# A change to a kernel

A Trainium2 kernel in raw Bass. Each change is traced through the code before it is run; then its result is given, and at the end why.

## The inputs

From the reference program:

~~~python
D_MODEL = 1024
BATCH = 1
SEQ = 256
DEPTH = 2
HEAD_DIM = 64
GLA_HEADS = 4
GLA_WIDTH = GLA_HEADS * HEAD_DIM
GLA_GATE_RANK = 16
GLA_TAU = 16.0
GLA_CHUNK = 64
RWKV_HEADS = 4
RWKV_WIDTH = RWKV_HEADS * HEAD_DIM
RWKV_DECAY_RANK = 64
RWKV_ICLR_RANK = 64
RWKV_VRES_RANK = 32
RWKV_GATE_RANK = 160
RWKV_GN_EPS = 64e-5
NSA_HEADS = 8
NSA_KV_HEADS = 2
NSA_WIDTH = NSA_HEADS * HEAD_DIM
NSA_KV_WIDTH = NSA_KV_HEADS * HEAD_DIM
NSA_CMP_BLOCK = 32
NSA_CMP_STRIDE = 16
NSA_CMP_HIDDEN = 256
NSA_SEL_BLOCK = 64
NSA_N_SELECT = 16
NSA_WINDOW = 512
NSA_SEL_QCHUNK = 32
NSA_WIN_QBLOCK = 128
ROPE_THETA = 10000.0
FFN_HIDDEN = ((8 * D_MODEL + 3 * 256 - 1) // (3 * 256)) * 256
DEEPNORM_ALPHA = (2 * DEPTH) ** 0.25
DEEPNORM_BETA = (8 * DEPTH) ** -0.25
LN_EPS = 1e-5
MASK_NEG = -1e30
GLA_COLS = (GLA_WIDTH, GLA_WIDTH, GLA_WIDTH, GLA_WIDTH, GLA_GATE_RANK)
RWKV_COLS = (RWKV_WIDTH, RWKV_WIDTH, RWKV_WIDTH,
             RWKV_DECAY_RANK, RWKV_ICLR_RANK, RWKV_GATE_RANK)
def setup_inputs(seed=0):
    out = dict(first_inputs(seed))
    for name, value in second_inputs(seed + 1).items():
        if name != "x":
            out[name + "_2"] = value
    return out
def setup_inputs(seed=0):
    import zlib
    import numpy as np
    out = dict(_drawn_inputs(seed))
    spreads = {}
    factors = {'gla_b_a': 3.488,
     'gla_ln_w': 3.44,
     'gla_ln_b': 5.336,
     'rwkv_w2': 3.671,
     'rwkv_a0': 4.145,
     'rwkv_v0': 4.907,
     'rwkv_k_k': 3.708,
     'rwkv_k_a': 3.529,
     'rwkv_ln_w': 2.919,
     'rwkv_ln_b': 4.886,
     'nsa_pos_k': 38.733,
     'nsa_pos_v': 8.0,
     'b_rg_a_2': 24.587,
     'b_rg_x_2': 6.806,
     'sinks_2': 6.31,
     'b_router_2': 3.296,
     'b_gu_2': 8.0,
     'b_down_2': 8.0}
    for name, (base, spread) in spreads.items():
        noise = np.random.default_rng([zlib.crc32(name.encode()), seed]).standard_normal(out[name].shape)
        drawn = base * np.exp(spread * noise) if base else spread * noise
        out[name] = jnp.asarray(drawn.astype(out[name].dtype))
    for name, factor in factors.items():
        out[name] = (out[name] * factor).astype(out[name].dtype)
    return out
~~~

## The kernel

This version passes the check below. Parts that the changes do not touch are left out, as marked.

~~~python
from contextlib import ExitStack
import numpy as np
import concourse.bass as bass
from concourse import mybir
F32 = mybir.dt.float32
I32 = mybir.dt.int32
ALU = mybir.AluOpType
ACT = mybir.ActivationFunctionType
AX = mybir.AxisListType
P = 128
T = 256
NT = T // P
D = 1024
KT = D // P
DEPTH = 2
HD = 64
# ... lines 17 to 23 left out
QC = 32
NQC = T // QC
# ... lines 26 to 33 left out
GELU_C, GELU_K = 0.7978845608028654, 0.044715
SLOT = 4096
RING = 4
S_IN, S_CMP, S_WO, S_GU, S_DN = 0, 7, 9, 11, 22
LAYER_SLOTS = 28
# ... lines 39 to 48 left out
def layout(fields):
    at, offsets = 0, {}
    for name, width in fields:
# ... lines 52 to 93 left out
    seen = 16 * np.arange(15)[None, None, :] + 31 <= pos
# ... lines 95 to 100 left out
def program(nc, dram):
    ctx = ExitStack()
    with ctx:
# ... lines 104 to 106 left out
        def S(name):
            if name not in sems:
                sems[name] = ctx.enter_context(nc.semaphore(name))
            return sems[name]
        ring = sb("ring", [P, RING, SLOT])
        X = sb("X", [P, NT, D])
        XT = sb("XT", [P, KT, T])
        OT = XT
# ... lines 115 to 121 left out
        SA = sb("SA", [P, 5120])
        SB = sb("SB", [P, 14336])
        SM = sb("SM", [P, 176])
        ps = ctx.enter_context(nc.psum_tensor("ps", [P, 8, 512], F32))
        ITI = SA[:, 5056:5056 + 8 + NITEM].bitcast(I32)
# ... lines 127 to 134 left out
        def view(region, at, shape):
            n = int(np.prod(shape))
            v = region[:, at:at + n]
            if len(shape) == 2:
                v = v.rearrange("p (a b) -> p a b", a=shape[0])
            elif len(shape) == 3:
                v = v.rearrange("p (a b c) -> p a b c", a=shape[0], b=shape[1])
            elif len(shape) == 4:
# ... lines 143 to 146 left out
        ident = cst("ident")
        LNW, LNB = view(SB, 0, [D]), view(SB, D, [D])
        SQ = view(SB, 2 * D, [D])
        arrived = [S(f"slot_arrived{b}") for b in range(RING)]
        def slot(i):
            return ring[:, i % RING, :]
        def need_slot(eng, i):
            eng.wait_ge(arrived[i % RING], 16 * (i // RING + 1))
        def released(i):
            if i < S_ADA:
                l, s = divmod(i, LAYER_SLOTS)
# ... lines 158 to 164 stand in the diff
                    return "ffn_ready", 11 * l + s - S_GU + 1
                return "down_ready", 6 * l + s - S_DN + 1
            if i < S_IN2:
# ... lines 168 to 180 left out
        def stream(sp, i):
# ... lines 182 to 184 left out
            sp.dma_start(slot(i), dram["stream"][i]).then_inc(arrived[i % RING], 16)
        def layer_params(sp, l):
            if l:
                for done in ("gla_out", "rw_out", "nsa_out"):
# ... lines 189 to 199 left out
        def first_sp(sp):
            sp.dma_start(X[:], dram["x"].rearrange("(t p) d -> p t d", p=P)).then_inc(S("x_loaded"), 16)
            sp.dma_start(CST[:], dram["const"]).then_inc(S("const_loaded"), 16)
            for l in range(DEPTH):
                for s in range(LAYER_SLOTS):
                    stream(sp, l * LAYER_SLOTS + s)
# ... lines 206 to 209 left out
                    if s == S_GU + 8:
                        norm_params(sp, 2 * l + 1)
                        if l + 1 < DEPTH:
# ... lines 213 to 262 left out
        def project_act(act, l, groups):
            for g in groups:
# ... lines 265 to 273 left out
                nc.scalar.activation(to, ps[:, proj_bank(g), 0:n], ACT.Copy,
                                     scale=HD ** -0.5 if g == 0 else 1.0).then_inc(S("proj_evac"), 1)
# ... lines 276 to 305 left out
        def head_norm_act(act, n):
            act.wait_ge(S("head_var"), n + 1)
            nc.scalar.activation(SM[:, 16:24], SM[:, 8:16], ACT.Sqrt).then_inc(S("head_std"), 1)
# ... lines 309 to 318 left out
        def gla_scores_pe(pe, l, tc):
            pe.wait_ge(S("gla_k"), NQC * l + tc + 1)
            if tc == 0:
                pe.wait_ge(S("proj_evac"), 15 * l + 13)
            for h in range(4):
                c, pb = h // 2, HD * (h % 2)
                for st in range(tc * QC // P + 1):
                    at = tc * QC if st == 0 else T + tc * QC - P
# ... lines 327 to 329 left out
        def gla_out_pe(pe, l):
            pe.wait_ge(S("gla_st"), 3 * (l + 1))
            pe.wait_ge(S("proj_evac"), 15 * (l + 1))
            pe.wait_ge(S("rw_init"), l + 1)
            for t in range(NT):
                for h in range(4):
                    for s in range(t + 1):
                        at = t * P if s == 0 else T
                        m = pe.matmul(ps[:, 4, (4 * t + h) * HD:(4 * t + h + 1) * HD], G_ST[:, h, at:at + P],
                                      TOK[:, s, h * HD:(h + 1) * HD], start=s == 0, stop=s == t)
            m.then_inc(S("gla_o"), 1)
        def back_pe(pe, n, XC, b):
            pe.wait_ge(S("head_out"), n + 1)
            X2 = XC.rearrange("p (t c) -> p t c", t=NT)
            for c in range(2):
                for t in range(NT):
                    m = pe.transpose(ps[:, b, c * T + t * P:c * T + (t + 1) * P], X2[:, t, c * P:(c + 1) * P], ident)
            m.then_inc(S("back_ps"), 1)
        def gla_decay_act(act, l, L):
            act.wait_ge(S("gla_zb"), l + 1)
            L(nc.scalar.activation(G_T0, G_T1, ACT.Abs))
            L(nc.scalar.activation(G_T0, G_T0, ACT.Exp, scale=-1.0))
# ... lines 352 to 355 left out
        def gla_key_act(act, l, tc):
            if tc >= 2:
                act.wait_ge(S("gla_k"), NQC * l + tc - 1)
            w, ref = (tc * QC // P + 1) * P, tc * QC + QC // 2 - 1
            for c in range(2):
                nc.scalar.activation(G_EK[tc % 2][:, c, 0:w], G_LB[:, c, 0:w], ACT.Exp, scale=-1.0,
                                     bias=G_LB[:, c, ref:ref + 1]).then_inc(S("gla_ek"), 1)
        def gla_decay_dve(v, l, I, L):
# ... lines 364 to 378 left out
            nc.vector.tensor_tensor(t14, lb4, lb4[:, :, QC // 2 - 1:QC // 2].broadcast_to([P, 2 * NQC, QC]),
# ... lines 380 to 384 left out
        def gla_key_dve(v, l, tc):
            v.wait_ge(S("gla_ek"), 2 * NQC * l + 2 * tc + 2)
            if tc >= 2:
                v.wait_ge(S("gla_sc"), NQC * l + tc - 1)
            w = (tc * QC // P + 1) * P
            nc.vector.scalar_tensor_tensor(out=G_KH[tc % 2][:, :, 0:w], in0=G_EK[tc % 2][:, :, 0:w], scalar=EXP_CAP,
                                           in1=HT[:, T_GK:T_GK + 2, 0:w], op0=ALU.min, op1=ALU.mult).then_inc(S("gla_k"), 1)
        def gla_mask_dve(v, l):
            v.wait_ge(S("gla_sc"), NQC * (l + 1))
            incl = cst("pairs")[:, P:2 * P].unsqueeze(1).broadcast_to([P, 4, P])
            nc.vector.tensor_tensor(G_ST[:, :, 0:P], ps[:, 0:4, 0:P], incl, ALU.mult).then_inc(S("gla_st"), 1)
            nc.vector.tensor_copy(G_ST[:, :, P:T], ps[:, 0:4, P:T]).then_inc(S("gla_st"), 1)
            nc.vector.tensor_tensor(G_ST[:, :, T:T + P], ps[:, 0:4, T:T + P], incl, ALU.mult).then_inc(S("gla_st"), 1)
        G_XC, G_SQ, G_SG = view(SA, 1536, [512]), view(SA, 2048, [512]), view(SA, 512, [512])
        def gla_norm_dve(v, l, I, L):
            v.wait_ge(S("gla_o"), l + 1)
            head_norm_dve(v, I, L, ps[:, 4, :].rearrange("p (a b) -> p a b", b=HD), LN_EPS, 0, 2 * l, G_XC, G_SQ)
            v.wait_ge(S("gla_sg"), l + 1)
# ... lines 403 to 413 stand in the diff
        E1, E2, E3 = (view(SB, 6144 + 512 * i, [2, T]) for i in range(3))
        DM, DM1 = view(SB, 4096, [2, T]), view(SB, 4608, [2, T])
        LW, AA, KK = (view(SB, 8192 + 512 * i, [2, T]) for i in range(3))
        XU, US = view(SB, 8704, [256]), view(SB, 8960, [256])
        RK = view(SB, 9216, [2, T])
        AR = view(SB, 9728, [2, 2, 2, P])
        BT, KTL = view(SB, 10752, [2, T]), view(SB, 11264, [2, T])
        SV = view(SB, 11776, [2, T])
        BK = view(SB, 11776, [2, 256])
        VT, GT = view(SB, 12288, [2, 256]), view(SB, 12800, [2, 256])
        S0 = view(SB, 13440, [2, 2, HD])
        LC = view(SB, 13440, [2, T])
        SCL = SM[:, 40:42]
        R_XC, R_SQ = view(SB, 9728, [512]), view(SB, 10240, [512])
        def rwkv_ranks_act(act, l, I):
            act.wait_ge(S("mixed"), l + 1)
            I(nc.scalar.activation(HT[0:64, T_WA, :], HT[0:64, T_WA, :], ACT.Tanh))
# ... lines 431 to 448 left out
        def rwkv_gates_act(act, l, I):
# ... lines 450 to 455 left out
            nc.scalar.activation(GT, ps[:, 5, :].rearrange("p (t c) -> p t c", t=NT), ACT.Copy).then_inc(S("rw_gates"), 1)
# ... lines 457 to 516 left out
        def rwkv_values_act(act, l):
            act.wait_ge(S("rw_vt_ps"), l + 1)
            nc.scalar.activation(VT, ps[:, 7, :].rearrange("p (t c) -> p t c", t=NT), ACT.Copy).then_inc(S("rw_vt"), 1)
# ... lines 520 to 531 left out
        def rwkv_pairs_pe(pe, l, u):
            j, h = divmod(u, 4)
            c, pb = h // 2, HD * (h % 2)
            if u >= 2:
                pe.wait_ge(S("rw_mm"), 8 * l + u - 1)
# ... lines 537 to 541 left out
        def rwkv_bk_act(act, l):
            act.wait_ge(S("rw_bk_ps"), l + 1)
            nc.scalar.activation(BK, ps[:, 7, :].rearrange("p (t c) -> p t c", t=2), ACT.Copy).then_inc(S("rw_bk"), 1)
        def rwkv_init_dve(v, l, I, L):
            v.wait_ge(S("rw_bonus"), l + 1)
            I(nc.vector.memset(S0, 0.0))
            L(nc.vector.tensor_copy(SM[:, 32:40], ps[:, 4, 0:8]))
            idb = ident.unsqueeze(1).broadcast_to([P, 8, P])
            I(nc.vector.tensor_copy(TM, idb))
            nc.vector.tensor_copy(TT, idb).then_inc(S("rw_init"), 1)
        def rwkv_mask_dve(v, l, u):
            v.wait_ge(S("rw_pairs"), 8 * l + u + 1)
            nc.vector.tensor_tensor(MM[:, u, :, :].rearrange("p a s -> p (a s)"), ps[:, 5 + u % 2, :], cst("pairs"),
                                    ALU.mult).then_inc(S("rw_mm"), 1)
        def inverse_level_dve(v, l, s):
            n, us = s // 2, slice(4 * (s % 2), 4 * (s % 2) + 4)
            if s >= 2:
                v.wait_ge(S("rw_z_ps"), 14 * l + s - 1)
            lev = cst("levels")[:, n * P:(n + 1) * P].unsqueeze(1).broadcast_to([P, 4, P])
            nc.vector.tensor_tensor(MK[:, us, :], MM[:, us, 0, :], lev, ALU.mult).then_inc(S("rw_mk"), 1)
        def inverse_update_dve(v, l, s):
            us = slice(4 * (s % 2), 4 * (s % 2) + 4)
            v.wait_ge(S("rw_dt"), 14 * l + s + 1)
            if s >= 2:
                v.wait_ge(S("rw_tm"), 28 * l + 2 * s - 2)
            for to, b in ((TM, 6), (TT, 7)):
                nc.vector.tensor_tensor(to[:, us, :], to[:, us, :], ps[:, b, :].rearrange("p (u s) -> p u s", u=4),
                                        ALU.add).then_inc(S("rw_tm"), 1)
        def inverse_product_pe(pe, l, s):
            if s == 0:
                pe.wait_ge(S("rw_init"), l + 1)
# ... lines 573 to 582 left out
        def inverse_update_pe(pe, l, s):
# ... lines 584 to 593 left out
        def inverse_product_act(act, l, s):
            act.wait_ge(S("rw_z_ps"), 14 * l + s + 1)
            if s >= 2:
                act.wait_ge(S("rw_dt"), 14 * l + s - 1)
            g = 4 * (s % 2)
            nc.scalar.activation(ZM[:, g:g + 4, :].rearrange("p u s -> p (u s)"), ps[:, 5, :], ACT.Copy).then_inc(S("rw_zc"), 1)
        def chunk_removed_pe(pe, l, j):
# ... lines 601 to 612 left out
        def chunk_solve_pe(pe, l, j):
            pe.wait_ge(S("rw_x"), 2 * l + j + 1)
            for h in range(4):
                m = pe.matmul(ps[:, 6, 256 + h * HD:256 + (h + 1) * HD], TT[:, 4 * j + h, :], XU[:, h * HD:(h + 1) * HD],
                              start=True, stop=True)
            m.then_inc(S("rw_u_ps"), 1)
        def chunk_out_pe(pe, l, j):
# ... lines 620 to 639 left out
        def chunk_removed_dve(v, l, j):
            v.wait_ge(S("rw_x_ps"), 2 * l + j + 1)
            if j:
                v.wait_ge(S("rw_x"), 2 * l + j)
            nc.vector.tensor_copy(XU, ps[:, 6, 0:256]).then_inc(S("rw_x"), 1)
        def chunk_solve_dve(v, l, j):
            v.wait_ge(S("rw_u_ps"), 2 * l + j + 1)
            if j:
                v.wait_ge(S("rw_y"), 2 * l + 1)
            nc.vector.tensor_copy(US, ps[:, 6, 256:512]).then_inc(S("rw_u"), 1)
        def chunk_state_dve(v, l, I):
            v.wait_ge(S("rw_s_ps"), l + 1)
            for h in range(4):
                c, rows = h // 2, slice(HD * (h % 2), HD * (h % 2) + HD)
                ins = nc.vector.tensor_scalar(S0[rows, c, h % 2, :], ps[rows, 5, c * HD:(c + 1) * HD],
                                              SCL[rows, c:c + 1], None, ALU.mult)
                if h < 3:
                    I(ins)
            ins.then_inc(S("rw_s"), 1)
        def rwkv_norm_dve(v, l, I, L):
            v.wait_ge(S("rw_y"), 2 * (l + 1))
            head_norm_dve(v, I, L, ps[:, 7, :].rearrange("p (a b) -> p a b", b=HD), RWKV_EPS, 2, 2 * l + 1, R_XC, R_SQ)
            bonus = SM[:, 32:40].unsqueeze(2).broadcast_to([P, 8, HD])
            L(nc.vector.tensor_tensor(R_SQ.rearrange("p (a b) -> p a b", b=HD),
                                      VT.rearrange("p t (h b) -> p (t h) b", b=HD), bonus, ALU.mult))
# ... lines 665 to 674 stand in the diff
            pe.wait_ge(S("proj_evac"), 15 * (l + 1))
            pe.wait_ge(S("gla_st"), 3 * (l + 1))
            for j in range(7):
                m = pe.matmul(ps[:, j // 2, (j % 2) * T:(j % 2 + 1) * T], cst("rot"), HT[:, T_KC + j, :], start=True, stop=True)
            m.then_inc(S("rope_ps"), 1)
        def rope_dve(v, l, I, L):
            v.wait_ge(S("rope_ps"), l + 1)
            x = HT[:, T_KC:T_KC + 7, :]
            cos, sin = (cst(n).unsqueeze(1).broadcast_to([P, 7, T]) for n in ("cos", "sin"))
            turned = bank(0, 4)[:, 0:7 * T].rearrange("p (j t) -> p j t", t=T)
            I(nc.vector.tensor_tensor(turned, turned, sin, ALU.mult))
            L(nc.vector.tensor_tensor(x, x, cos, ALU.mult))
            nc.vector.tensor_tensor(x, x, turned, ALU.add).then_inc(S("rope"), 1)
            v.wait_ge(S("rope"), l + 1)
        def cmp_pool(pool, l):
# ... lines 690 to 695 stand in the diff
                    src = HT[rows, tile, :].rearrange("p (c j w) -> p w j c", j=8, w=2)
                    pos = par(emb)[rows, :].rearrange("p (j w) -> p w j", w=2)
                    for w in range(2):
                        for half in range(2):
                            ins = nc.gpsimd.tensor_tensor(
                                N_FL[i][HD * w:HD * (w + 1), 8 * half:8 * half + 8, 15 * g:15 * g + 15],
# ... lines 702 to 733 stand in the diff
            L(nc.vector.tensor_scalar(y, y, GELU_K, 1.0, ALU.mult, ALU.add))
            nc.vector.tensor_tensor(y, y, x, ALU.mult).then_inc(S("tanh_in"), 1)
            v.wait_ge(S("tanh"), n + 1)
# ... lines 737 to 761 stand in the diff
            return 1 if kind == 0 else t + 1
        def tiles_before(n):
            return sum(key_tiles(m) for m in range(n))
        def width(kind, t):
            return 15 if kind == 0 else P * (t + 1)
        def attention_keys(kind, g):
            rows = slice(HD * g, HD * (g + 1))
            if kind == 0:
                return N_KC[rows, :]
            return HT[rows, {1: T_KS, 2: T_KW, 3: 4}[kind], :]
        def attention_values(kind, g, k):
            if kind == 0:
                return N_VC[0:15, g, :]
            if kind == 3:
                return V2[:, k, HD * g:HD * (g + 1)]
            return NV[:, k, (kind - 1) * P + HD * g:(kind - 1) * P + HD * (g + 1)]
        def attention_scores_pe(pe, n):
            kind, t, g = UNITS[n]
            w, q0 = width(kind, t), 0 if kind == 3 else T_Q
            pe.wait_ge(S("att_raw"), n)
            rows = slice(HD * g, HD * (g + 1))
            for j in range(4):
# ... lines 784 to 800 stand in the diff
                    m = pe.matmul(ps[HD * g:HD * (g + 1), 3 + t, j * P:(j + 1) * P], attention_values(kind, g, k),
                                  N_PT[0:kw, x % 4, j * P:(j + 1) * P], start=first and j == 0, stop=True, skip_group_check=True)
                m.then_inc(S("att_pv"), 1)
        def attention_exp_act(act, n):
            kind, t, g = UNITS[n]
            w = width(kind, t)
            act.wait_ge(S("att_max"), n + 1)
            if kind == 3:
                nc.scalar.activation(RG[:, n % 2, :], RG[:, n % 2, :], ACT.Exp).then_inc(S("att_sink"), 1)
            for j in range(4):
                nc.scalar.activation(N_P[:, n % 2, j, 0:w], N_P[:, n % 2, j, 0:w], ACT.Exp, scale=HD ** -0.5,
                                     bias=MX[:, n % 2, j:j + 1], accum_out=RS[:, n % 2, j:j + 1]).then_inc(S("att_exp"), 1)
        def attention_out_act(act, n):
            kind, t, g = UNITS[n]
            kw = min(width(kind, t), P)
            for k in range(key_tiles(n)):
                x = tiles_before(n) + k
# ... lines 818 to 824 stand in the diff
            v.wait_ge(S("att_scores"), n + 1)
            if n >= 2:
                v.wait_ge(S("att_t_ps"), tiles_before(n - 1))
            raw = bank(0, 2)[:, 0:4 * w].rearrange("p (j k) -> p j k", j=4)
            if kind == 0:
                mask = cst("cmp_add")[:, 15 * t:15 * t + 15].unsqueeze(1).broadcast_to([P, 4, 15])
                nc.vector.tensor_tensor(to[:, :, 0:15], raw, mask, ALU.add).then_inc(S("att_raw"), 1)
            else:
                if t and kind == 3:
                    prev = cst("prev_add").unsqueeze(1).broadcast_to([P, 4, P])
                    I(nc.vector.tensor_tensor(to[:, :, 0:P], raw[:, :, 0:P], prev, ALU.add))
                elif t:
# ... lines 837 to 841 left out
            if kind == 3:
# ... lines 843 to 849 left out
        def attention_scale_dve(v, n, L):
            kind, t, g = UNITS[n]
            w, rs, rg = width(kind, t), RS[:, n % 2, :], RG[:, n % 2, :]
            v.wait_ge(S("att_exp"), 4 * (n + 1))
            if kind == 3:
                v.wait_ge(S("att_sink"), n - NU * DEPTH + 1)
                L(nc.vector.tensor_tensor(rs, rs, rg, ALU.add))
            L(nc.vector.reciprocal(rg, rs))
            if kind != 3:
                gate = N_GT[:, t, :].rearrange("p (i b) -> p i b", b=3)[:, 4 * g:4 * g + 4, kind]
                L(nc.vector.tensor_tensor(rg, rg, gate, ALU.mult))
            if kind == 0:
                L(nc.vector.tensor_scalar(rg, rg, cst("cmp_any")[:, t:t + 1], None, ALU.mult))
            to = N_P[:, n % 2, :, 0:w]
            nc.vector.tensor_tensor(to, to, rg.unsqueeze(2).broadcast_to([P, 4, w]), ALU.mult).then_inc(S("att_p"), 1)
        def attention_merge_dve(v, n, I):
            v.wait_ge(S("att_pv"), tiles_before(n))
            for t in range(NT):
                ins = nc.vector.tensor_copy(OT[:, 4 if n <= NU * DEPTH else 0:8 if n <= NU * DEPTH else 4, t * P:(t + 1) * P],
                                            ps[:, 3 + t, :].rearrange("p (j q) -> p j q", j=4))
                if t == 0:
                    I(ins)
            ins.then_inc(S("nsa_out"), 1)
        def mix_out_pe(pe, l):
            for done in ("gla_out", "rw_out", "nsa_out"):
# ... lines 875 to 949 left out
        MOD = view(SB, 4096, [6, D])
# ... lines 951 to 958 left out
        def second_sp(sp):
            for done in ("gla_out", "rw_out", "nsa_out"):
                sp.wait_ge(S(done), DEPTH)
# ... lines 962 to 964 left out
            for i in range(S_ADA, S_MOE):
                stream(sp, i)
                if i == S_ADA + 2 * RING:
                    sp.wait_ge(S("x_ready"), 2 * DEPTH)
# ... lines 969 to 1005 left out
        def modulated_dve(v, n, I, L):
            v.wait_ge(S("gain_loaded"), 32)
            scale, shift = MOD[:, 3 * n + 1, :], MOD[:, 3 * n, :]
# ... lines 1009 to 1037 left out
        def project2_act(act):
            for g in range(8):
# ... lines 1040 to 1046 left out
                nc.scalar.activation(to, src, ACT.Copy).then_inc(S("proj2_evac"), 1)
        LSL = SM[:, 100:104]
        def lru_act(act, I, L):
# ... lines 1050 to 1061 left out
            nc.scalar.activation(RA, RA, ACT.Tanh, scale=-1.0).then_inc(S("lru_decay"), 1)
            act.wait_ge(S("mult2"), 1)
            nc.scalar.activation(RA, RA, ACT.Sqrt).then_inc(S("lru_mult"), 1)
            act.wait_ge(S("tanh_in"), DEPTH + 1)
            nc.scalar.activation(RI, RA, ACT.Tanh, scale=GELU_C).then_inc(S("tanh"), 1)
# ... lines 1067 to 1073 left out
        def lru_dve(v, I, L):
# ... lines 1075 to 1111 left out
            v.wait_ge(S("gelu"), DEPTH + 1)
            nc.vector.tensor_tensor(OT[:, 4:8, :], XC2, RI, ALU.mult).then_inc(S("lru_out"), 1)
        def merge_dve(v, I, L):
            attention_merge_dve(v, len(UNITS), I)
            v.wait_ge(S("nsa_out"), DEPTH + 1)
            v.wait_ge(S("lru_out"), 1)
            nc.vector.tensor_tensor(SQM, OT[:], OT[:], ALU.mult).then_inc(S("merge_sq"), 1)
# ... lines 1119 to 1140 left out
            v.wait_ge(S("x_ready"), 2 * DEPTH + 1)
# ... lines 1142 to 1173 left out
        def router_pe(pe):
            pe.wait_ge(S("xt_ready"), 4 * 6)
            pe.wait_ge(S("x_ready"), 2 * DEPTH + 1)
# ... lines 1177 to 1291 left out
        def moe_pe(pe):
# ... lines 1293 to 1340 left out
            for t in range(1):
                pe.transpose(ps[:, 0, 0:P], ident, ident).then_inc(S("moe_done"), 1)
        def moe_act(act):
            with act.Fori(0, moe_pairs(act)) as it:
                for q in range(2):
                    if q == 0:
                        act.wait_ge(S("moe_xe_ps"), it + 1)
                        for g in range(2):
                            nc.scalar.activation(XE[:, 4 * g:4 * g + 4, :].rearrange("p k s -> p (k s)"), ps[:, 2 + g, :],
                                                 ACT.Copy).then_inc(S("moe_xe"), 1)
                    act.wait_ge(S("moe_g"), it * 2 + q + 1)
                    nc.scalar.activation(ES, EG, ACT.Sigmoid, scale=SWIGLU_ALPHA).then_inc(S("moe_sig"), 1)
                    act.wait_ge(S("moe_ht_ps"), it * 2 + q + 1)
                    nc.scalar.activation(EHT.rearrange("p f s -> p (f s)"), ps[:, 2, :], ACT.Copy).then_inc(S("moe_ht"), 1)
                    act.wait_ge(S("moe_pt_ps"), it * 2 + q + 1)
                    act.wait_ge(S("moe_sc"), it * 2 + q + 1)
                    nc.scalar.activation(EPT, ps[:, 2, 0:T], ACT.Copy).then_inc(S("moe_pt"), 1)
# ... lines 1358 to 1394 left out
        def final_dve(v, I, L):
# ... lines 1396 to 1402 left out
            v.wait_ge(S("x_ready"), 2 * DEPTH + 2)
            rms_dve(v, 2, L)
            v.wait_ge(S("gain_loaded"), 48)
# ... lines 1406 to 1433 stand in the diff
            first_sp(sp)
            second_sp(sp)
            moe_sp(sp)
# ... lines 1437 to 1440 left out
        def _(pool):
            for l in range(DEPTH):
                cmp_pool(pool, l)
        @block.tensor
        def _(pe):
            pe.wait_ge(S("const_loaded"), 16)
            for l in range(DEPTH):
# ... lines 1448 to 1450 left out
                rwkv_ranks_pe(pe, l)
                project_pe(pe, l, (5,))
# ... lines 1453 to 1489 stand in the diff
            modulation_pe(pe)
            transpose_x_pe(pe, 4, HF, ("h_ready", 1))
# ... lines 1492 to 1494 left out
            pe.wait_ge(S("proj2_evac"), 8)
            attention_scores_pe(pe, NU * DEPTH)
# ... lines 1497 to 1502 stand in the diff
            router_pe(pe)
            moe_pe(pe)
        @block.scalar
        def _(act):
            I, L = link(act, "act_step")
            act.wait_ge(S("const_loaded"), 16)
            for l in range(DEPTH):
# ... lines 1510 to 1516 left out
                gla_query_act(act, l)
                project_act(act, l, (11, 12))
# ... lines 1519 to 1541 stand in the diff
            rms_act(act, 0, ("x_ready", 2 * DEPTH))
            project2_act(act)
            lru_act(act, I, L)
            attention_exp_act(act, NU * DEPTH)
            for n in range(NU * DEPTH, len(UNITS)):
                if n + 1 < len(UNITS):
                    attention_exp_act(act, n + 1)
                attention_out_act(act, n)
            merge_act(act)
            rms_act(act, 1, ("x_ready", 2 * DEPTH + 1))
            router_act(act)
            moe_act(act)
            rms_act(act, 2, ("x_ready", 2 * DEPTH + 2))
        @block.vector
        def _(v):
            I, L = link(v, "dve_step")
            v.wait_ge(S("const_loaded"), 16)
            for l in range(DEPTH):
                transpose_x_dve(v, 2 * l)
                mix_dve(v, l, I, L)
# ... lines 1562 to 1608 stand in the diff
                transpose_x_dve(v, 2 * l + 1)
                ffn_dve(v, l)
                layer_norm_dve(v, 2 * l + 1, 4, ("down_ready", 6 * (l + 1)), I, L)
# ... lines 1612 to 1615 left out
            attention_scores_dve(v, NU * DEPTH, I, L)
            for n in range(NU * DEPTH, len(UNITS)):
                if n + 1 < len(UNITS):
                    attention_scores_dve(v, n + 1, I, L)
                attention_scale_dve(v, n, L)
# ... lines 1621 to 1626 left out
def slots_of(w, cols):
    k, n = w.shape
    return w.reshape(k // P, P, n // cols, cols).transpose(2, 1, 0, 3).reshape(n // cols, P, SLOT)
def channels(v):
    return np.asarray(v).reshape(-1, P).T
def lay_out(a):
# ... lines 1633 to 1637 left out
    layer = np.zeros((DEPTH, P, LAYER_COLS), f)
    head_norm = np.zeros((DEPTH, 4 * 256), f)
    def put(to, fields, name, value, rows=slice(0, P), at=0):
        x = fields[name][0] + at
        to[rows, x:x + value.shape[1]] = value
    for l in range(DEPTH):
# ... lines 1644 to 1649 left out
        cols = np.concatenate([gla[:, 0:512], rw[:, 0:512], rw[:, 512:768], rw[:, 768:896], rw[:, 896:1024], misc,
                               kv[1], kv[0], kv[2], kv[4], nsa[:, qperm][:, 0:512],
                               kv[3], kv[5], nsa[:, 1280:1304], zero(104), gla[:, 512:1024]], 1)
        s = l * LAYER_SLOTS
        stream[s:s + 7] = slots_of(cols, 512)
        for i, name in enumerate(("nsa_wk1", "nsa_wv1")):
            stream[s + S_CMP + i] = a[name][l].reshape(16, P, 256).transpose(1, 0, 2).reshape(P, SLOT)
# ... lines 1657 to 1690 left out
    cols = np.concatenate([w[:, qperm], w[:, 512:640], w[:, 768:1280], w[:, 1280:1792], w[:, 640:768], np.zeros((D, 256), f)], 1)
# ... lines 1692 to 1731 left out
~~~

## The check

Each version is built for the chip and then run in the instruction-level simulator with its race detector on. The run must end, and the outputs must be finite and agree with the reference within bounds. A version can fail by a data race, a semaphore race, a deadlock, NaN or inf, wrong values, a read of memory that it has not written, or a refusal by the build. The simulator fills memory that was never written with NaN and refuses most reads of bytes that still belong to an earlier tile. The race detector takes semaphore waits and drains, with what follows from them, as order. Queue order serves between TensorE's matmuls and transposes, except in the row-tile case below; on another engine it does not order a compute instruction's write after an earlier compute instruction's read, whatever the distance. It also counts as data races, when nothing orders them, two engines on one PSUM bank and 32-partition quadrant, reads included; two matmuls from different row tiles of one tiling mode into one bank and quadrant; and two Pool instructions in which different Q7 cores both read or both write the same 16 partitions, the cores being counted from each operand's start partition. A wait on an engine's compute instruction covers its earlier compute instructions. Most reads of SBUF or PSUM bytes last written under another tensor's name are refused, padding included.

## Change 1, to the kernel above

~~~diff
--- before.py
+++ after.py
@@ -158,7 +158,7 @@
                 if s < S_CMP:
                     return "proj_ready", 15 * l + [2, 4, 6, 8, 10, 13, 15][s]
                 if s < S_WO:
-                    return "cmp_hidden", 2 * l + s - S_CMP + 1
+                    return "cmp_hidden", l + 1
                 if s < S_GU:
                     return "mix_ready", 2 * l + s - S_WO + 1
                 if s < S_DN:
@@ -403,11 +403,10 @@
             sg, xc = (a.rearrange("p (t c) -> p t c", t=NT) for a in (G_SG, G_XC))
             L(nc.vector.tensor_tensor(sg, sg, TOK[:, :, 256:512], ALU.mult))
             nc.vector.tensor_tensor(xc, xc, sg, ALU.mult).then_inc(S("head_out"), 1)
-        def gla_end_act(act, l):
+        def gla_gate_act(act, l):
             act.wait_ge(S("gla_st"), 3 * (l + 1))
             nc.scalar.activation(G_SG.rearrange("p (t c) -> p t c", t=NT), TOK[:, :, 256:512],
                                  ACT.Sigmoid).then_inc(S("gla_sg"), 1)
-            head_norm_act(act, 2 * l)
         MM = view(SB, 0, [8, 4, P])
         TM, TT = view(SB, 4096, [8, P]), view(SB, 5120, [8, P])
         ZM, MK = view(SB, 6144, [8, P]), view(SB, 7168, [8, P])
@@ -665,10 +664,10 @@
             L(nc.vector.tensor_tensor(R_XC, R_XC, R_SQ, ALU.add))
             nc.vector.tensor_tensor(R_XC, R_XC, GT.rearrange("p t c -> p (t c)"), ALU.mult).then_inc(S("head_out"), 1)
         flat_xt = XT[:].rearrange("p k t -> p (k t)")
-        N_FL = [view(SA, 4096 + 480 * i, [16, 30]) for i in range(2)]
-        N_GT = view(SA, 5056, [NT, 24])
-        N_GE = [view(flat_xt, 512 * (i + 1), [512]) for i in range(3)]
-        N_HID, N_KC, N_VC = view(SB, 13952, [4, 30]), view(SB, 14072, [15]), view(SB, 14087, [2, HD])
+        N_FL = [view(SA, 4096 + 512 * i, [16, 32]) for i in range(2)]
+        N_GE = [view(flat_xt, 512 + 256 * i, [256]) for i in range(3)]
+        N_HID, N_KC, N_VC = view(SB, 13952, [2, 64]), view(SB, 14080, [15]), view(SB, 14095, [2, HD])
+        N_GT = view(SB, 14223, [NT, 24])
         N_P, N_PT = view(SA, 2048, [2, 4, T]), view(SA, 0, [4, 512])
         MX, RS, RG = (view(SM, 48 + 8 * i, [2, 4]) for i in range(3))
         def rope_pe(pe, l):
@@ -690,6 +689,9 @@
             pool.wait_ge(S("rope"), l + 1)
             pool.wait_ge(S("gla_o"), l + 1)
             pool.wait_ge(S("par_loaded"), 16 * (l + 1))
+            for i in range(2):
+                nc.gpsimd.memset(N_FL[i][:, :, 30:32], 0.0).then_inc(S("cmp_blocks"), 1)
+                pool.wait_ge(S("cmp_blocks"), 18 * l + i + 1)
             for i, (tile, emb) in enumerate(((T_KC, "pos_k"), (T_VC, "pos_v"))):
                 for g in range(2):
                     rows = slice(HD * g, HD * (g + 1))
@@ -702,32 +704,33 @@
                                 src[:, w, :, half:half + 15],
                                 pos[:, w, 8 * half:8 * half + 8].unsqueeze(2).broadcast_to([HD, 8, 15]), ALU.add)
                             ins.then_inc(S("cmp_blocks"), 1)
-        def cmp_hidden_pe(pe, l, i):
-            if i == 0:
-                pe.wait_ge(S("gla_out"), l + 1)
-            need_slot(pe, l * LAYER_SLOTS + S_CMP + i)
-            pe.wait_ge(S("cmp_blocks"), 16 * l + 8 * (i + 1))
-            w = slot(l * LAYER_SLOTS + S_CMP + i).rearrange("p (j n) -> p j n", j=16)
+        def cmp_hidden_pe(pe, l):
+            pe.wait_ge(S("gla_out"), l + 1)
+            pe.wait_ge(S("cmp_blocks"), 18 * (l + 1))
+            w = []
+            for i in range(2):
+                need_slot(pe, l * LAYER_SLOTS + S_CMP + i)
+                w.append(slot(l * LAYER_SLOTS + S_CMP + i).rearrange("p (j n) -> p j n", j=16))
             for j in range(16):
-                m = pe.matmul(ps[0:30, 4, i * 256:(i + 1) * 256], N_FL[i][:, j, :], w[:, j, :], start=j == 0, stop=j == 15)
+                for i in range(2):
+                    m = pe.matmul(ps[32 * i:32 * (i + 1), 4, 0:256], N_FL[i][:, j, :], w[i][:, j, :], start=j == 0, stop=j == 15)
             m.then_inc(S("cmp_hidden"), 1)
         def cmp_turn_pe(pe, l):
             pe.wait_ge(S("gelu"), l + 1)
-            for i in range(4):
-                m = pe.transpose(ps[:, 4, i * 30:(i + 1) * 30], N_GE[0][0:30, i * P:(i + 1) * P], ident[0:30, 0:30])
+            for i in range(2):
+                m = pe.transpose(ps[:, 4, i * 64:(i + 1) * 64], N_GE[0][0:64, i * P:(i + 1) * P], ident[0:64, 0:64])
             m.then_inc(S("cmp_hid_ps"), 1)
         def cmp_out_pe(pe, l):
             pe.wait_ge(S("cmp_hid"), l + 1)
             wk, wv = (par(n).rearrange("p (a d) -> p a d", a=2) for n in ("wk2", "wv2"))
             for g in range(2):
-                cols = slice(15 * g, 15 * g + 15)
                 for a in range(2):
-                    pe.matmul(ps[HD * g:HD * (g + 1), 4, 128:143], wk[:, a, :], N_HID[:, a, cols], start=a == 0, stop=a == 1)
+                    pe.matmul(ps[HD * g:HD * (g + 1), 4, 128:143], wk[:, a, :], N_HID[:, a, 15 * g:15 * g + 15],
+                              start=a == 0, stop=a == 1)
             for g in range(2):
-                cols = slice(15 * g, 15 * g + 15)
                 for a in range(2):
-                    m = pe.matmul(ps[0:15, 4, 256 + HD * g:256 + HD * (g + 1)], N_HID[:, 2 + a, cols], wv[:, a, :],
-                                  start=a == 0, stop=a == 1)
+                    m = pe.matmul(ps[0:15, 4, 256 + HD * g:256 + HD * (g + 1)], N_HID[:, a, 32 + 15 * g:32 + 15 * g + 15],
+                                  wv[:, a, :], start=a == 0, stop=a == 1)
             m.then_inc(S("cmp_kv_ps"), 1)
         def gelu_dve(v, L, n, x, y, t, to):
             L(nc.vector.tensor_tensor(y, x, x, ALU.mult))
@@ -737,25 +740,24 @@
             L(nc.vector.scalar_tensor_tensor(out=t, in0=t, scalar=1.0, in1=x, op0=ALU.add, op1=ALU.mult))
             nc.vector.tensor_scalar(to, t, 0.5, None, ALU.mult).then_inc(S("gelu"), 1)
         def cmp_hidden_dve(v, l, L):
-            v.wait_ge(S("cmp_hidden"), 2 * (l + 1))
-            x, y, t = (a[0:30, :] for a in N_GE)
-            L(nc.vector.tensor_copy(x, ps[0:30, 4, :]))
+            v.wait_ge(S("cmp_hidden"), l + 1)
+            x, y, t = (a[0:64, :] for a in N_GE)
+            L(nc.vector.tensor_copy(x, ps[0:64, 4, 0:256]))
             gelu_dve(v, L, l, x, y, t, x)
         def cmp_turn_dve(v, l):
             v.wait_ge(S("cmp_hid_ps"), l + 1)
-            nc.vector.tensor_copy(N_HID.rearrange("p a b -> p (a b)"), ps[:, 4, 0:120]).then_inc(S("cmp_hid"), 1)
+            nc.vector.tensor_copy(N_HID.rearrange("p a b -> p (a b)"), ps[:, 4, 0:128]).then_inc(S("cmp_hid"), 1)
         def cmp_out_dve(v, l, I):
             v.wait_ge(S("cmp_kv_ps"), l + 1)
             I(nc.vector.tensor_copy(N_KC, ps[:, 4, 128:143]))
             nc.vector.tensor_copy(N_VC[0:15, :, :], ps[0:15, 4, 256:384].rearrange("p (g d) -> p g d", g=2)).then_inc(S("cmp_kv"), 1)
         def cmp_act(act, l):
             act.wait_ge(S("tanh_in"), l + 1)
-            nc.scalar.activation(N_GE[2][0:30, :], N_GE[1][0:30, :], ACT.Tanh, scale=GELU_C).then_inc(S("tanh"), 1)
+            nc.scalar.activation(N_GE[2][0:64, :], N_GE[1][0:64, :], ACT.Tanh, scale=GELU_C).then_inc(S("tanh"), 1)
         def nsa_gate_act(act, l):
-            act.wait_ge(S("gla_o"), l + 1)
             nc.scalar.activation(N_GT, NV[:, :, 256:280], ACT.Sigmoid).then_inc(S("nsa_gate"), 1)
-        FIRST_UNITS = [(kind, t, g) for kind, t in ((1, 0), (2, 0), (1, 1), (2, 1), (0, 0), (0, 1)) for g in range(2)]
-        UNITS = FIRST_UNITS * DEPTH + [(3, t, g) for t in range(NT) for g in range(2)]
+        FIRST_UNITS = [(kind, t, g) for kind, t in ((1, 1), (2, 1), (1, 0), (2, 0), (0, 0), (0, 1)) for g in range(2)]
+        UNITS = FIRST_UNITS * DEPTH + [(3, t, g) for t in (1, 0) for g in range(2)]
         NU = len(FIRST_UNITS)
         def key_tiles(n):
             kind, t, g = UNITS[n]
@@ -784,17 +786,25 @@
                 m = pe.matmul(bank(0, 2)[:, j * w:(j + 1) * w], HT[rows, q0 + j, t * P:(t + 1) * P],
                               attention_keys(kind, g)[:, 0:w], start=True, stop=True)
             m.then_inc(S("att_scores"), 1)
-        def attention_out_pe(pe, n):
+        def turn_bank(n, k):
+            return 2 + k
+        def attention_turn_pe(pe, n):
             kind, t, g = UNITS[n]
             pe.wait_ge(S("att_p"), n + 1)
             kw = min(width(kind, t), P)
             for k in range(key_tiles(n)):
                 x = tiles_before(n) + k
-                if x:
-                    pe.wait_ge(S("att_pt"), x)
+                free = x if key_tiles(n) == 1 else x - 1
+                if free > 0:
+                    pe.wait_ge(S("att_pt"), free)
                 for j in range(4):
-                    m = pe.transpose(ps[0:kw, 2, j * P:(j + 1) * P], N_P[:, n % 2, j, k * P:k * P + kw], ident)
+                    m = pe.transpose(ps[0:kw, turn_bank(n, k), j * P:(j + 1) * P], N_P[:, n % 2, j, k * P:k * P + kw], ident)
                 m.then_inc(S("att_t_ps"), 1)
+        def attention_out_pe(pe, n):
+            kind, t, g = UNITS[n]
+            kw = min(width(kind, t), P)
+            for k in range(key_tiles(n)):
+                x = tiles_before(n) + k
                 pe.wait_ge(S("att_pt"), x + 1)
                 first = k == 0 and kind in (1, 3)
                 for j in range(4):
@@ -818,7 +828,7 @@
                 act.wait_ge(S("att_t_ps"), x + 1)
                 if x >= 4:
                     act.wait_ge(S("att_pv"), x - 3)
-                nc.scalar.activation(N_PT[0:kw, x % 4, :], ps[0:kw, 2, :], ACT.Copy).then_inc(S("att_pt"), 1)
+                nc.scalar.activation(N_PT[0:kw, x % 4, :], ps[0:kw, turn_bank(n, k), :], ACT.Copy).then_inc(S("att_pt"), 1)
         def attention_scores_dve(v, n, I, L):
             kind, t, g = UNITS[n]
             w, to, mx = width(kind, t), N_P[:, n % 2, :, :], MX[:, n % 2, :]
@@ -1406,28 +1416,124 @@
             for t in range(NT):
                 nc.vector.scalar_tensor_tensor(out=X[:, t, :], in0=X[:, t, :], scalar=SM[:, 98 + t:99 + t], in1=LNW,
                                                op0=ALU.mult, op1=ALU.mult).then_inc(S("final"), 1)
-        HALF_LEVELS, ATT_LAG = 14, 3
-        def attention_step_pe(pe, l, u):
-            if 0 <= u < NU:
-                if u == 0:
-                    pe.wait_ge(S("rope"), l + 1)
-                if UNITS[u][0] == 0 and u == 8:
-                    pe.wait_ge(S("cmp_kv"), l + 1)
-                attention_scores_pe(pe, NU * l + u)
-            if 1 <= u <= NU:
-                if u == 5:
-                    pe.wait_ge(S("cmp_kv"), l + 1)
-                attention_out_pe(pe, NU * l + u - 1)
-        def attention_step_act(act, l, u):
-            if 1 <= u <= NU:
-                attention_out_act(act, NU * l + u - 1)
-            if 0 <= u < NU:
-                attention_exp_act(act, NU * l + u)
-        def attention_step_dve(v, l, u, I, L):
-            if 1 <= u <= NU:
-                attention_scale_dve(v, NU * l + u - 1, L)
-            if 0 <= u < NU:
-                attention_scores_dve(v, NU * l + u, I, L)
+        HALF_LEVELS, ATT_LAG = 14, 5
+        STEPS = HALF_LEVELS + 6
+        ROPE, GLA_NORM, GLA_BACK, CMP_HIDDEN, CMP_GELU, CMP_TURN, CMP_OUT = 0, 1, 2, 4, 5, 6, 7
+        def unit_scores(u):
+            return 0 <= u < NU
+        def unit_turn(u):
+            return 1 <= u <= NU
+        def unit_out(u):
+            return 2 <= u <= NU + 1
+        def mixers_pe(pe, l):
+            for u in range(8):
+                gla_scores_pe(pe, l, u)
+                rwkv_pairs_pe(pe, l, u)
+            rope_pe(pe, l)
+            inverse_product_pe(pe, l, 0)
+            for s in range(STEPS):
+                u, at = s - ATT_LAG, NU * l + s - ATT_LAG
+                j, part = divmod(s - HALF_LEVELS, 3)
+                if s + 1 < HALF_LEVELS:
+                    inverse_product_pe(pe, l, s + 1)
+                if unit_scores(u):
+                    if u == 0:
+                        pe.wait_ge(S("rope"), l + 1)
+                    if u == NU - 4:
+                        pe.wait_ge(S("cmp_kv"), l + 1)
+                    attention_scores_pe(pe, at)
+                if s < HALF_LEVELS:
+                    inverse_update_pe(pe, l, s)
+                else:
+                    (chunk_removed_pe, chunk_solve_pe, chunk_out_pe)[part](pe, l, j)
+                if s == 0:
+                    gla_out_pe(pe, l)
+                if s == GLA_BACK:
+                    back_pe(pe, 2 * l, G_XC, 4)
+                if s == CMP_HIDDEN:
+                    cmp_hidden_pe(pe, l)
+                if s == CMP_TURN:
+                    cmp_turn_pe(pe, l)
+                if s == CMP_OUT:
+                    cmp_out_pe(pe, l)
+                if unit_turn(u):
+                    attention_turn_pe(pe, at - 1)
+                if unit_out(u):
+                    if u == 2:
+                        pe.wait_ge(S("cmp_kv"), l + 1)
+                    attention_out_pe(pe, at - 2)
+            back_pe(pe, 2 * l + 1, R_XC, 5)
+        def mixers_act(act, l):
+            for u in range(NQC):
+                gla_key_act(act, l, u)
+                if u == 1:
+                    rwkv_bk_act(act, l)
+            inverse_product_act(act, l, 0)
+            for s in range(STEPS):
+                u, at = s - ATT_LAG, NU * l + s - ATT_LAG
+                if s + 1 < HALF_LEVELS:
+                    inverse_product_act(act, l, s + 1)
+                if s == 0:
+                    nsa_gate_act(act, l)
+                    gla_gate_act(act, l)
+                if s == GLA_NORM:
+                    head_norm_act(act, 2 * l)
+                if s == CMP_GELU:
+                    cmp_act(act, l)
+                if unit_scores(u):
+                    attention_exp_act(act, at)
+                if unit_turn(u):
+                    attention_out_act(act, at - 1)
+            head_norm_act(act, 2 * l + 1)
+        def mixers_dve(v, l, I, L):
+            gla_key_dve(v, l, 0)
+            gla_key_dve(v, l, 1)
+            rwkv_init_dve(v, l, I, L)
+            for u in range(8):
+                rwkv_mask_dve(v, l, u)
+                if u + 2 < NQC:
+                    gla_key_dve(v, l, u + 2)
+            v.wait_ge(S("rw_mm"), 8 * (l + 1))
+            inverse_level_dve(v, l, 0)
+            inverse_level_dve(v, l, 1)
+            gla_mask_dve(v, l)
+            v.wait_ge(S("rw_init"), l + 1)
+            for s in range(STEPS):
+                u, at = s - ATT_LAG, NU * l + s - ATT_LAG
+                j, part = divmod(s - HALF_LEVELS, 3)
+                if unit_turn(u):
+                    attention_scale_dve(v, at - 1, L)
+                if unit_scores(u):
+                    if u == 0:
+                        v.wait_ge(S("nsa_gate"), l + 1)
+                    attention_scores_dve(v, at, I, L)
+                if s < HALF_LEVELS:
+                    inverse_update_dve(v, l, s)
+                    if s + 2 < HALF_LEVELS:
+                        inverse_level_dve(v, l, s + 2)
+                elif part == 0:
+                    chunk_removed_dve(v, l, j)
+                elif part == 1:
+                    chunk_solve_dve(v, l, j)
+                elif j == 0:
+                    chunk_state_dve(v, l, I)
+                if s == ROPE:
+                    rope_dve(v, l, I, L)
+                if s == GLA_NORM:
+                    gla_norm_dve(v, l, I, L)
+                if s == GLA_BACK:
+                    v.wait_ge(S("back_ps"), 2 * l + 1)
+                    nc.vector.tensor_copy(OT[:, 0:2, :].rearrange("p c t -> p (c t)"), ps[:, 4, :]).then_inc(S("gla_out"), 1)
+                if s == CMP_GELU:
+                    cmp_hidden_dve(v, l, L)
+                if s == CMP_TURN:
+                    cmp_turn_dve(v, l)
+                if s == CMP_OUT:
+                    cmp_out_dve(v, l, I)
+            rwkv_norm_dve(v, l, I, L)
+            attention_merge_dve(v, NU * (l + 1), I)
+            v.wait_ge(S("back_ps"), 2 * l + 2)
+            nc.vector.tensor_copy(OT[:, 2:4, :].rearrange("p c t -> p (c t)"), ps[:, 5, :]).then_inc(S("rw_out"), 1)
         block = ctx.enter_context(nc.Block())
         @block.sync
         def _(sp):
@@ -1453,37 +1559,7 @@
                 rwkv_norm_pe(pe, l)
                 project_pe(pe, l, (6,))
                 rwkv_bonus_pe(pe, l)
-                for u in range(8):
-                    gla_scores_pe(pe, l, u)
-                    rwkv_pairs_pe(pe, l, u)
-                inverse_product_pe(pe, l, 0)
-                for s in range(HALF_LEVELS):
-                    if s + 1 < HALF_LEVELS:
-                        inverse_product_pe(pe, l, s + 1)
-                    inverse_update_pe(pe, l, s)
-                    if s == 0:
-                        gla_out_pe(pe, l)
-                        rope_pe(pe, l)
-                    if s == 2:
-                        back_pe(pe, 2 * l, G_XC, 4)
-                    if s == 4:
-                        cmp_hidden_pe(pe, l, 0)
-                    if s == 5:
-                        cmp_hidden_pe(pe, l, 1)
-                    if s == 6:
-                        cmp_turn_pe(pe, l)
-                    if s == 7:
-                        cmp_out_pe(pe, l)
-                    attention_step_pe(pe, l, s - ATT_LAG)
-                chunk_removed_pe(pe, l, 0)
-                attention_step_pe(pe, l, HALF_LEVELS - ATT_LAG)
-                chunk_solve_pe(pe, l, 0)
-                attention_step_pe(pe, l, HALF_LEVELS - ATT_LAG + 1)
-                chunk_out_pe(pe, l, 0)
-                chunk_removed_pe(pe, l, 1)
-                chunk_solve_pe(pe, l, 1)
-                chunk_out_pe(pe, l, 1)
-                back_pe(pe, 2 * l + 1, R_XC, 5)
+                mixers_pe(pe, l)
                 mix_out_pe(pe, l)
                 transpose_x_pe(pe, 2 * l + 1, X, ("x_ready", 2 * l + 1))
                 ffn_pe(pe, l)
@@ -1497,6 +1573,7 @@
             for n in range(NU * DEPTH, len(UNITS)):
                 if n + 1 < len(UNITS):
                     attention_scores_pe(pe, n + 1)
+                attention_turn_pe(pe, n)
                 attention_out_pe(pe, n)
             merge_pe(pe)
             transpose_x_pe(pe, 5, HF, ("h_ready", 2))
@@ -1519,23 +1596,7 @@
                 rwkv_decay_act(act, l, I)
                 rwkv_values_act(act, l)
                 project_act(act, l, (13, 14))
-                for u in range(NQC):
-                    gla_key_act(act, l, u)
-                    if u == 1:
-                        rwkv_bk_act(act, l)
-                inverse_product_act(act, l, 0)
-                for s in range(HALF_LEVELS):
-                    if s + 1 < HALF_LEVELS:
-                        inverse_product_act(act, l, s + 1)
-                    if s == 0:
-                        gla_end_act(act, l)
-                        nsa_gate_act(act, l)
-                    if s == 5:
-                        cmp_act(act, l)
-                    attention_step_act(act, l, s - ATT_LAG)
-                attention_step_act(act, l, HALF_LEVELS - ATT_LAG)
-                attention_step_act(act, l, HALF_LEVELS - ATT_LAG + 1)
-                head_norm_act(act, 2 * l + 1)
+                mixers_act(act, l)
                 layer_norm_act(act, 2 * l)
                 ffn_act(act, l)
                 layer_norm_act(act, 2 * l + 1)
@@ -1562,47 +1623,7 @@
                 rwkv_square_dve(v, l, I, L)
                 gla_decay_dve(v, l, I, L)
                 rwkv_prepare_dve(v, l, I, L)
-                for u in range(8):
-                    gla_key_dve(v, l, u)
-                    if u == 1:
-                        rwkv_init_dve(v, l, I, L)
-                    rwkv_mask_dve(v, l, u)
-                gla_mask_dve(v, l)
-                v.wait_ge(S("rw_mm"), 8 * (l + 1))
-                inverse_level_dve(v, l, 0)
-                inverse_level_dve(v, l, 1)
-                v.wait_ge(S("rw_init"), l + 1)
-                for s in range(HALF_LEVELS):
-                    inverse_update_dve(v, l, s)
-                    if s + 2 < HALF_LEVELS:
-                        inverse_level_dve(v, l, s + 2)
-                    if s == 0:
-                        gla_norm_dve(v, l, I, L)
-                    if s == 1:
-                        rope_dve(v, l, I, L)
-                    if s == 2:
-                        v.wait_ge(S("back_ps"), 2 * l + 1)
-                        nc.vector.tensor_copy(OT[:, 0:2, :].rearrange("p c t -> p (c t)"), ps[:, 4, :]).then_inc(S("gla_out"), 1)
-                        v.wait_ge(S("nsa_gate"), l + 1)
-                    if s == 5:
-                        cmp_hidden_dve(v, l, L)
-                    if s == 6:
-                        cmp_turn_dve(v, l)
-                    if s == 7:
-                        cmp_out_dve(v, l, I)
-                    attention_step_dve(v, l, s - ATT_LAG, I, L)
-                v.wait_ge(S("cmp_kv"), l + 1)
-                chunk_removed_dve(v, l, 0)
-                attention_step_dve(v, l, HALF_LEVELS - ATT_LAG, I, L)
-                chunk_solve_dve(v, l, 0)
-                attention_step_dve(v, l, HALF_LEVELS - ATT_LAG + 1, I, L)
-                chunk_state_dve(v, l, I)
-                chunk_removed_dve(v, l, 1)
-                chunk_solve_dve(v, l, 1)
-                attention_merge_dve(v, NU * (l + 1), I)
-                rwkv_norm_dve(v, l, I, L)
-                v.wait_ge(S("back_ps"), 2 * l + 2)
-                nc.vector.tensor_copy(OT[:, 2:4, :].rearrange("p c t -> p (c t)"), ps[:, 5, :]).then_inc(S("rw_out"), 1)
+                mixers_dve(v, l, I, L)
                 if l == 0:
                     v.wait_ge(S("x_loaded"), 16)
                 layer_norm_dve(v, 2 * l, 0, ("mix_ready", 2 * (l + 1)), I, L)
~~~

### Trace

1. Hunks in order.
 - `released`: slots 7 and 8 both release at `cmp_hidden` l+1.
 - `gla_end_act` becomes `gla_gate_act`, without `head_norm_act`.
 - `N_FL` takes SA 4096..5120, `N_GE` XT 512..1280, and `N_HID`, `N_KC`, `N_VC`, `N_GT` SB 13952..14271.
 - `cmp_pool` gains two memsets; `cmp_blocks` goes from 16 to 18 per layer.
 - Compression uses rows 0:64 of bank 4.
 - `nsa_gate_act` loses its `gla_o` wait.
 - Units are reordered, with t=1 first. Turning is split from PV and uses banks 2 and 3.
 - `mixers_pe/act/dve` replace the inline loops: lag 5, 20 steps. The last loops gain `attention_turn_pe`.

2. Layout. `N_HID` is 128 wide, ending at 14080. `N_KC` ends at 14095, `N_VC` at 14223 and `N_GT` at 14271, under 14336. LC ends at 13952. `N_FL` ends at 5120, exactly SA. Nothing among these overlaps.

3. Pool. In layer 0 the memsets raise `cmp_blocks` to 1 and 2, each followed by a wait for that value. Sixteen adds take it to 18. In layer 1 the waits are for 19 and 20, and the end is 36. PE waits for 18 and 36. Could Q7 cores collide? The memset covers partitions 64..79 with core 4, while an add starting at 64 uses core 0. The Trainium skill's GPSIMD page says consecutive Pool instructions are no barrier between cores; the two waits order them. Layer 1's memsets follow the `rope` wait, whose chain passes PE's wait for 18. Columns 30 and 31 are written before the matmul reads them.

4. Compression matmul. i=0 writes `ps[0:32,4,0:256]` and i=1 writes `ps[32:64,4,0:256]`, both groups open and interleaved. Does the second `start` clear the first's bits? The Trainium skill's PSUM page makes the zero region bank × written quadrant, so quadrants 0 and 1 are independent. Both use K=128, one row tile. The two transposes give `[128,64]` each, 128 columns. Key tokens sit at 15g and value tokens at 32+15g, matching the reads in `cmp_out_pe`.

5. Ring. PE needs slots 7 and 8 together; these are ring places 3 and 0, filled after slots 3 and 4 are released. The single `cmp_hidden` increment follows both uses. No circle.

6. `nsa_gate_act` reads NV, which earlier projection evacuation wrote, and the `gla_o` wait is gone. Does anything order it? ACT has passed `rw_z_ps` 14l+1 in `inverse_product_act(0)`. PE now runs `rope_pe`, with `proj_evac` 15(l+1), before `inverse_product_pe(0)`. The chain covers NV. DVE waits `nsa_gate` before its first unit. Closed by that `proj_evac` wait.

7. Score phase. DVE does key 0, key 1, init, then mask u and key u+2. PE's scores 2 need key 2, which needs `gla_sc` 8l+1 and comes after mask 0, fed by pairs 0. All available. ACT's key 2 waits for `gla_k` 8l+1, already given. `gla_mask_dve` needs only finished scores, and `rope_pe` waits `gla_st` 3(l+1) before overwriting banks 0..3. No circle.

8. `rwkv_init_dve` now precedes mask 0, so `rw_pairs` 8l+1 no longer stands before its writes to TM/TT (SB 4096..6144) and S0 (over LC). Might late reads of DM or LC in `rwkv_prepare_dve` be unordered against them? `v.wait_ge(S("rw_bonus"), l + 1)` stands first. Whether that increment follows the last preparation step depends on omitted lines of the bonus and the preparation. This stays open; no printed line shows a violation.

9. Step 0 to 2. PE issues product 1, update 0, `gla_out_pe`; DVE does update 0, level 2 and rope. Step 1: DVE's norm meets ACT's `gla_gate_act` of step 0 and `head_norm_act` of step 1. Step 2: `back_pe` waits `head_out`, and DVE copies bank 4. `cmp_hidden_pe` at step 4 waits `gla_out`. Bank 4 changes hands only under waits.

10. Steps 5 to 7. Step 5: PE scores 0; DVE scores 0, then GELU; ACT tanh, then exp 0. GELU does not need exp. Step 6: PE waits `gelu`, then turns unit 0 after DVE's scale 0. Step 7: `cmp_out_pe` precedes out(0), which waits `cmp_kv`. DVE reaches `cmp_out_dve` after scale 1, scores 2 and update 7, all fed by earlier PE instructions. No deadlock.

11. Turn banks. Units 0..3 have two tiles, x=0..7. Tile x=4 uses bank 2 and waits `att_pt` 3, so x=2 is copied. x=5 waits 4, so x=3 is copied. Unit 4, x=8, waits 8. Layer 1's unit 12 has x=16 and waits only 15, though x=15 also used bank 2. Race? PE's out(11) had already waited `att_pt` 16. The same closes x=32.

12. Bank 3 is both turn bank k=1 and the PV bank for t=0. All t=1 selection and window units come first; out(3) waits `att_pt` 8, so ACT's last read of bank 3 is over before out(4). `(0,1)` has one tile, in bank 2. The last phase uses t=1 then t=0 likewise. `start` falls on each kind 1 unit at j=0, before kinds 2 and 0 accumulate there.

13. `N_PT`. ACT's x=4 copy waits `att_pv` 1 from step 7, before unit 2 is turned at step 8. At step 10, turn(4) needs copy 7, which needs `att_pv` 4 from out(1) at step 8. `N_P`: DVE scores n waits `att_t_ps` `tiles_before(n-1)`, covering unit n-2, turned a step earlier. `att_exp` and that same wait protect MX, RS and RG.

14. Tail. Steps 14..19 give j=0 parts 0..2 and j=1 parts 0..2. Turn ends at step 17 and out(11) at step 18. State runs at step 16, the second removal at 17. ACT's `head_norm_act` follows exp 11 and copy 11, while DVE's norm follows the loop. `attention_merge_dve` waits for all 16 tiles per layer; the XT tiles it overwrites were `N_GE`, finished before `cmp_kv`. Counts agree.

15. Forecast. No printed line gives a certain fault. The riskiest visible access is the reuse of bank 3 for turning and PV, closed by `pe.wait_ge(S("att_pt"), x + 1)` in out(3). The residual risk is a same-engine write after read at the earlier `rwkv_init_dve`, where the wait for `rw_bonus` stands first. A pass is expected; a data race is the alternative.

Verdict before the run: it passes the check (chance of passing: 73 in 100).

### Result

The version passed the check.

## Why change 1 passed

A near version failed with a data race:

~~~text
RaceCondition: Serialization hazard (Pool instruction with Q7 core 4 writing SBUF partitions 64-79 then Pool instruction with Q7 core 0 writing SBUF partitions 64-79): the earlier instruction is Pool instruction #5 and engine Pool is only synchronized with Pool instructions through #4 when the current instruction issues; two Q7 cores both reading, or both writing, the same 16 SBUF partitions at the same time can corrupt data and hang the Pool engine (seen on trn2 hardware). Make the Pool engine wait for the earlier instruction's completion before it issues the current one.
Earlier instruction:
[cut]
~~~

From that version to this one:

~~~diff
--- before.py
+++ after.py
@@ -690,6 +690,8 @@
             pool.wait_ge(S("gla_o"), l + 1)
             pool.wait_ge(S("par_loaded"), 16 * (l + 1))
+            for i in range(2):
+                nc.gpsimd.memset(N_FL[i][:, :, 30:32], 0.0).then_inc(S("cmp_blocks"), 1)
+                pool.wait_ge(S("cmp_blocks"), 18 * l + i + 1)
             for i, (tile, emb) in enumerate(((T_KC, "pos_k"), (T_VC, "pos_v"))):
-                nc.gpsimd.memset(N_FL[i][:, :, 30:32], 0.0).then_inc(S("cmp_blocks"), 1)
                 for g in range(2):
                     rows = slice(HD * g, HD * (g + 1))
~~~

The easiest place to break is the new padding in `cmp_pool`. `N_FL[i][:, :, 30:32]` starts at partition 0, so core 4 writes partitions 64-79. The adds write `N_FL[i][HD * w:HD * (w + 1), ...]`. With w=1 the operand starts at 64, so core 0 writes those partitions. The columns differ (30:32 against 0:30), but the rule goes by partitions.

The deciding rule comes from the check's text and the message: two Q7 cores must not both write the same 16 partitions in Pool instructions that nothing orders. The GPSIMD page supplies the reason queue order does not help: consecutive Pool instructions are no barrier between cores.

The near version put each memset inside the i loop with no wait. Its message reports core 4 and then core 0 writing 64-79. The cut text does not name the pair, but in `cmp_pool` only a memset reaches 64-79 from a start of 0, and only a w=1 add writes them from a start of 64. The passing version issues both memsets first, each followed by `pool.wait_ge(S("cmp_blocks"), 18 * l + i + 1)`: values 1 and 2, then 19 and 20. All 16 adds come later; those with an output start of 0 end at partition 63, and those with a start of 64 all write partitions 64-79 with core 0. Layer 1's memsets wait for `rope`, downstream of PE's `cmp_blocks` wait for 18. The chip was not run.

The trace in hindsight. The forecast was right. Step 3 decided it: it set core 4 of the memset against core 0 of an add starting at 64 and closed the pair with the two waits, which is the pair the near version's message points to. One statement in step 14 is false: the merge writes XT tiles 4 to 7, of which only tile 4 held part of `N_GE` (`N_GE[2]`); tiles 2 and 3, which held the rest, are overwritten by the `rw_out` copy. The conclusion is not affected, since `N_GE` is finished before `cmp_kv`. The counts of 18 and 36 on `cmp_blocks`, the tile waits in step 11 and the step numbers in steps 13 and 14 all recount as stated.

Step 8 rested on left-out lines of the bonus and the preparation; the pass settles its doubt for the simulator only. Step 15 named bank 3 and `rwkv_init_dve` as the chief risks and left out the Pool pair.

To carry over. When a full-height Pool memset is added beside Pool instructions whose outputs start at partition 64, work out which Q7 core writes each group of 16 partitions from each operand's start, and look for a completion wait between the two even if their columns are disjoint.
